# A change to a kernel

A Trainium2 kernel in raw Bass. Each change is traced through the code before it is run; then its result is given, and at the end why.

## The inputs

From the reference program:

~~~python
D_MODEL = 2048
BATCH = 1
SEQ = 512
DEPTH = 2
D_MIX = D_MODEL
SSD_WIDTH = D_MIX // 2
SSD_HEAD_DIM = 64
SSD_HEADS = SSD_WIDTH // SSD_HEAD_DIM
SSD_GROUPS = 2
SSD_STATE = 128
SSD_CONV = 4
SSD_CHUNK = 128
SSD_CONV_DIM = SSD_WIDTH + 2 * SSD_GROUPS * SSD_STATE
CFM_WIDTH = D_MIX // 4
CFM_KERNEL = 31
ATT_WIDTH = D_MIX // 4
ATT_HEAD_DIM = 64
ATT_V_DIM = 2 * ATT_HEAD_DIM
ATT_HEADS = ATT_WIDTH // ATT_V_DIM
Q_BLOCK = 128
ROPE_THETA = 10000.0
EPS = 1e-6
SPLIT_SIZES = (
    SSD_WIDTH,
    SSD_CONV_DIM,
    SSD_HEADS,
    CFM_WIDTH,
    CFM_WIDTH,
    CFM_WIDTH,
    ATT_HEADS * 2 * ATT_HEAD_DIM,
    ATT_HEADS * 2 * ATT_HEAD_DIM,
    ATT_HEADS * ATT_V_DIM,
    ATT_WIDTH,
)
D_IN = 6160
DEPTH_2 = 1
PLE_DIM = 256
ATT_HEADS_2 = 16
ATT_HD = 64
ATT_W = ATT_HEADS_2 * ATT_HD
ROT_DIM = ATT_HD // 4
ROPE_THETA_2 = 500000.0
DILATION_CFG = ((128, 1), (512, 4), (2048, 16))
HG_HEADS = 8
HG_DK = 128
HG_DV = 128
HG_W = HG_HEADS * HG_DV
HG_CHUNK = 64
def setup_inputs(seed=0):
    out = dict(first_inputs(seed))
    for name, value in second_inputs(seed + 1).items():
        if name != "x":
            out[name + "_2"] = value
    return out
def setup_inputs(seed=0):
    import zlib
    import numpy as np
    out = dict(_drawn_inputs(seed))
    spreads = {}
    factors = {'norm_w': 3.254,
     'ssd_conv_b': 3.446,
     'ssd_norm_w': 5.198,
     'cfm_conv_b': 8.0,
     'cfm_ln_w': 8.0,
     'cfm_ln_b': 8.0,
     'att_q_norm_w': 8.0,
     'att_k_norm_w': 8.0,
     'att_lambda_q1': 2.686,
     'att_lambda_k1': 4.326,
     'att_lambda_q2': 5.711,
     'att_lambda_k2': 8.0,
     'att_subln_w': 8.0,
     'lb_fwd_2': 64.0,
     'lb_bwd_2': 64.0,
     'ssd_d': 8.0,
     'g_pre_2': 5.572,
     'g_post_2': 8.0,
     'g_hg_2': 8.0,
     'g_ple_2': 7.817}
    for name, (base, spread) in spreads.items():
        noise = np.random.default_rng([zlib.crc32(name.encode()), seed]).standard_normal(out[name].shape)
        drawn = base * np.exp(spread * noise) if base else spread * noise
        out[name] = __import__('jax').numpy.asarray(drawn.astype(out[name].dtype))
    for name, factor in factors.items():
        out[name] = (out[name] * factor).astype(out[name].dtype)
    return out
~~~

## The kernel

This version passes the check below. Parts that the changes do not touch are left out, as marked.

~~~python
import math
from contextlib import ExitStack
import numpy as np
import concourse.bass as bass
from concourse import mybir
F32 = mybir.dt.float32
F32R = mybir.dt.float32r
I32 = mybir.dt.int32
ALU = mybir.AluOpType
ACT = mybir.ActivationFunctionType
AX = mybir.AxisListType
P = 128
T = 512
D = 2048
KT = D // P
NC = T // P
DEPTH = 2
EPS = 1e-6
SSD_W, SSD_H, SSD_HD = 1024, 16, 64
# ... lines 20 to 28 left out
def _columns(spec):
    at, out = 0, {}
    for name, n in spec:
        out[name] = at
        at += n
    return out, at
PAR1, NPAR1 = _columns([
# ... lines 36 to 42 stand in the diff
NLEV = 6 * 4 * 32
LEVELS = (16, 8, 4, 2, 1, 0)
TWO_PI = 2.0 * math.pi
LOG_FLOOR = -64.0 * math.log(2.0)
PI_PARTS = (6.28125, 0.00193023681640625, 5.066394805908203e-06)
PI_PARTS = PI_PARTS + (TWO_PI - sum(PI_PARTS),)
class Signal:
    def __init__(self, sem, when, step):
        self.sem, self.step, self.value, self.when = sem, step, 0, when
    def inc(self, *event):
        self.value += self.step
        if event:
            self.when[event] = self.value
        return self.sem, self.step
    def mark(self, *event):
        self.when[event] = self.value
    def at(self, *event):
        return self.sem, self.when.get(event, 1)
    def now(self):
        return self.sem, self.value
# ... lines 63 to 65 left out
class Signals:
    def __init__(self, ctx, nc, when):
        def signal(name, step=1):
            return Signal(ctx.enter_context(nc.semaphore(f"s_{name}")), when.setdefault(name, {}), step)
        self.unit, self.pe, self.act, self.dve = signal("unit"), signal("pe"), signal("act"), signal("dve")
        self.hi, self.lo = signal("hi"), signal("lo")
        self.piece = [[signal(f"piece{b}{n}", 16) for n in range(PIECES)] for b in range(2)]
# ... lines 73 to 81 stand in the diff
    if h == 3:
        return [("az", l, 1), ("az", l, 2), ("az", l, 3)]
    return [("k", l, h + 1), ("v", l, h + 1), ("q", l, h + 2) if h < 2 else ("az", l, 0)]
def band_after(i):
    return ([(n, 2, i + 1) for n in ("bq", "bk", "bv", "bg")] if i < 7
# ... lines 87 to 89 left out
def _numbered():
    names = []
    for l in range(DEPTH):
# ... lines 93 to 100 left out
            names += att_after(l, h)
        names += [("wo", l, j) for j in range(KT)]
    for i in range(8):
        names += [(n, 2, i) for n in ("bq", "bk", "bv", "bg")]
# ... lines 105 to 111 stand in the diff
FIRST = {l: [("bc", l, v) for v in range(4)] for l in range(DEPTH)}
FIRST[2] = [(n, 2, 0) for n in ("bq", "bk", "bv", "bg")]
UNSCALED = [name for names in FIRST.values() for name in names]
BY_DVE = frozenset(u for name, u in UNIT.items() if (name[0] == "wo" and name[1] < DEPTH) or name in UNSCALED)
def _banks():
    bank, last, held = {}, {}, {}
    for name, u in UNIT.items():
# ... lines 119 to 124 left out
        elif name in UNSCALED and FIRST[l].index(name) >= 2:
            b = {2: 4, 3: 2}[FIRST[l].index(name)]
        bank[u], last[u], held[b] = b, held.get(b), u
# ... lines 128 to 138 left out
PIECES = 4
PIECE = KT * P // PIECES
CS16 = [slice(k * P, (k + 1) * P) for k in range(KT)]
M31 = CFM_K - 1
CS = [slice(c * P, (c + 1) * P) for c in range(NC)]
# ... lines 144 to 146 left out
def par2(m, name, j=0, n=1):
    return m.par2[:, PAR2[name] + j:PAR2[name] + j + n]
def gain(m, stage):
    return par1(m, "norm_w", 0, KT) if stage < DEPTH else par2(m, "g_pre", 0, KT)
def cols(t, table, name, n):
    return t[:, table[name]:table[name] + n]
def chunks(ap):
    return ap.rearrange("p (c n) -> p c n", n=P)
def flat(ap):
    return ap.rearrange("p a n -> p (a n)")
# ... lines 157 to 160 left out
        self.nc, self.at = nc, (nc.sbuf_base + 31) // 32 * 32
        big = self.tile
        self.xT = big("xT", [P, KT, T])
        self.y = self.xT
        self.h_hi, self.h_lo = big("h_hi", [P, KT, T], F32R), big("h_lo", [P, KT, T], F32R)
        self.w_raw = [big(f"w_raw{b}", [P, KT * P]) for b in range(2)]
        self.w_hi = [big(f"w_hi{b}", [P, KT * P], F32R) for b in range(2)]
        self.w_lo = [big(f"w_lo{b}", [P, KT * P], F32R) for b in range(2)]
        self.con = big("con", [P, NCON])
        self.ident, self.ones, self.tri = (cols(self.con, CON, n, P) for n in ("ident", "ones", "tri"))
        self.pick = cols(self.con, CON, "pick", SSD_H)
        self.sumsq, self.newton = big("sumsq", [P, T]), big("newton", [P, T])
        self.raw_m = [big(f"raw{n}", [P, MARGIN + T]) for n in range(5)]
        self.raw = [r[:, MARGIN:] for r in self.raw_m]
        self.par1, self.par2 = big("par1", [P, NPAR1]), big("par2", [P, NPAR2])
        self.rs_ssd = big("rs_ssd", [P, T])
        self.lqk, self.lam = big("lqk", [P, 2]), big("lam", [P, 4])
        self.lb, self.one_lb, self.less_lb = (big(n, [P, 2, 8]) for n in ("lb", "one_lb", "less_lb"))
        self.bank = [ctx.enter_context(nc.psum_tensor(f"bank{b}", [P, T], F32)) for b in range(8)]
        self.base = self.at
        self.at = SBUF_END - 4 * NCON1
# ... lines 182 to 186 left out
        self.rec, self.last = Recurrent(self), Last(self)
# ... lines 188 to 195 left out
        self.at = self.base
# ... lines 197 to 199 left out
        self.sq = [m.bank[b] for b in (4, 5, 6, 7)]
# ... lines 201 to 204 left out
        self.rs, self.tmp, self.root = m.rs_ssd, m.raw[4], m.bank[6]
# ... lines 206 to 217 left out
        m.at = m.norm.end
# ... lines 219 to 222 left out
        self.parts = m.raw[3]
# ... lines 224 to 230 left out
        self.mu, self.rs, self.tmp = t("mu"), t("rs"), t("tmp")
# ... lines 232 to 240 left out
        m.at = m.cfm.uc_end
        self.wT = [t(f"wT{b}", [P, NC, P]) for b in range(2)]
        m.at = m.cfm.end
# ... lines 244 to 252 left out
        self.sq = [m.bank[2 + b] for b in range(2)]
# ... lines 254 to 260 left out
        m.at = m.norm.end
# ... lines 262 to 269 left out
class Recurrent:
    def __init__(self, m):
# ... lines 272 to 277 left out
        m.at = m.band.low_end
        self.gx = t("gx", [P, 2, T])
        assert m.at <= m.norm.end
        m.at = m.norm.end
# ... lines 282 to 287 left out
        self.diag = weights[:, :].rearrange("p (c n) -> p c n", n=T + P)
        assert m.at >= m.band.end
        self.cum, self.gz = t("cum", [P, 2, NC, P + 1]), t("gz")
class Last:
# ... lines 292 to 315 stand in the diff
    t, bank = nc.tensor, m.bank
    pe, act, dve = s.pe, s.act, s.dve
    def leave(*name):
        pe.mark("fence", *name)
    def begin(u):
        if LAST[u] is not None:
            t.wait_ge(*(dve if LAST[u] in BY_DVE else act).at("evac", LAST[u]))
    def tiles(u, lo, hi):
        b = u % 2
        for k in range(lo, hi):
            if k % (KT // PIECES) == 0:
                t.wait_ge(*s.lo.at(u, k // (KT // PIECES)))
# ... lines 328 to 333 left out
    def unit(name, part=0, parts=1):
        u, size = UNIT[name], KT // parts
        if part == 0:
            begin(u)
        tiles(u, part * size, part * size + size)
# ... lines 339 to 341 left out
    def behind(names, stage, lo, hi, free=None):
        us = [UNIT[name] for name in names]
        if lo == 0:
            for u in us:
                begin(u)
        for k in range(lo, hi):
            if stage is not None:
                t.wait_ge(*dve.at("h_lo", stage, k))
            for u in us:
                mm = tiles(u, k, k + 1)
            if k < KT - 1 and (free is not None or k % 4 == 3):
                mm.then_inc(*pe.inc("free", free, k))
            if k < KT - 1 and k % 4 == 3:
                pe.mark("piece", us[0], k // 4)
    def mean_square(*name):
        t.matmul(bank[2][:, :], m.ones, m.sumsq[:, :], start=True, stop=True).then_inc(*pe.inc("ms", *name))
    def first_pair():
        behind(FIRST[0][0:2], ("raw", 0), 0, KT)
    def norm(stage):
        behind(FIRST[stage][0:2], ("raw", stage), 0, 4)
        t.wait_ge(*dve.at("sumsq", stage - 1, KT - 1))
        mean_square("norm", stage)
        behind(FIRST[stage][0:2], ("raw", stage), 4, KT)
    def ssd(l):
        q = m.ssd
        t.wait_ge(*s.wd.at(l))
        for k in range(0, KT, 4):
            if l == 0 and k == 8:
                t.wait_ge(*s.con.at("con"))
                t.wait_ge(*dve.at("sumsq", "x", KT - 1))
# ... lines 372 to 377 left out
        t.wait_ge(*dve.at("ms", "norm", l))
        behind(FIRST[l][2:4], None, 0, 2, l)
        t.wait_ge(*act.at("dt_parts", l))
        t.matmul(bank[3][0:SSD_H, :], m.pick, q.parts[:, :], start=True, stop=True).then_inc(*pe.inc("dt", l))
        behind(FIRST[l][2:4], None, 2, 4, l)
        t.wait_ge(*dve.at("lqk", l))
        t.matmul(bank[5][:, 0:2], m.ones[0:64, :], m.lqk[0:64, :], start=True, stop=True).then_inc(*pe.inc("lam", l))
# ... lines 385 to 511 left out
    def attention(l):
# ... lines 513 to 524 left out
        def turn(h, qb):
            n = 4 * h + qb
            ps = (bank[3], bank[7])[qb % 2]
# ... lines 528 to 677 left out
    def recurrent():
# ... lines 679 to 722 left out
        def finish(j):
            t.wait_ge(*act.at("osq", 3, j))
            t.matmul(bank[7][:, :], m.ones, q.th[0][:, :], start=True, stop=True).then_inc(*pe.inc("ms", "rec", j))
        def freeing(name, part):
# ... lines 727 to 730 left out
            mm.then_inc(*pe.inc("read", 2, part))
# ... lines 732 to 756 left out
        gate, pair = ("hg", 2, 7), (("wo", 2, 0), ("wo", 2, 1))
        def keep_running(n):
            spare = bank[BANK[UNIT["hg", 2, 6]]]
            t.wait_ge(*act.at("evac", UNIT["hg", 2, 6]))
# ... lines 761 to 779 left out
        behind(pair, ("out", 2), 0, 4)
        combine(7)
        behind(pair, ("out", 2), 4, 6)
        finish(7)
        behind(pair, ("out", 2), 6, KT)
# ... lines 785 to 849 stand in the diff
            norm(l)
        ssd(l)
        conformer(l)
        attention(l)
# ... lines 854 to 858 left out
def scalar_engine(nc, io, m, s):
    a, bank = nc.scalar, m.bank
# ... lines 861 to 865 left out
    def evac(name, dst):
# ... lines 867 to 869 left out
        a.activation(dst, bank[BANK[u]][:, :], ACT.Copy).then_inc(*act.inc("evac", u))
    def rstd(dst, tmp, *name):
        a.wait_ge(*dve.at("ms", *name))
        a.wait_ge(*act.now())
        a.activation(dst, tmp, ACT.Abs_reciprocal_sqrt).then_inc(*act.inc("rs", *name))
    def silu_parts(src, half, th, *name):
        a.wait_ge(*act.now())
        a.activation(half, src, ACT.Copy, scale=0.5).then_inc(*act.inc())
        a.wait_ge(*act.now())
        a.activation(th, src, ACT.Tanh, scale=0.5).then_inc(*act.inc("silu", *name))
    def keep_x(stage, j):
        if j % 4 == 3:
            at = slice(j - 3, j + 1)
            a.dma_start(io["xs"][at, :, :].rearrange("a p n -> p a n"), m.xT[:, at, :]).then_inc(*s.xs.inc("x", stage))
    def fetch_x(stage):
        for n in range(4):
            at = slice(4 * n, 4 * n + 4)
            a.wait_ge(*dve.at("h_lo", ("out", stage), 4 * n + 3))
            kept = io["x"] if stage == 0 else io["xs"]
            a.dma_start(m.xT[:, at, :], kept[at, :, :].rearrange("a p n -> p a n")).then_inc(*s.xr[n].inc(stage))
    def round_y(stage, lo, hi):
        a.wait_ge(*act.now())
        a.activation(flat(m.h_hi[:, lo:hi, :]), flat(m.y[:, lo:hi, :]), ACT.Copy).then_inc(*act.inc("h_hi", stage, lo))
    def raw_hi(stage, j, src):
        a.wait_ge(*act.now())
        a.activation(m.h_hi[:, j, :], src, ACT.Copy, scale=gain(m, stage)[:, j:j + 1]).then_inc(*act.inc("h_hi", ("raw", stage), j))
    def first_pair():
        q = m.first
        a.dma_start(m.par1[:, :], io["par1"][0, :, :]).then_inc(*s.par.inc(0))
        a.wait_ge(*dve.at("zeroed"))
        a.activation(m.newton[:, 0:1], m.sumsq[:, 0:1], ACT.Square).then_inc(*act.inc())
        a.wait_ge(*s.par.at(0))
        def square(n):
            if n >= 4:
                a.wait_ge(*dve.at("sumsq", "x", n - 4))
            a.wait_ge(*act.now())
            a.activation(q.sq[n % 4][:, :], m.xT[:, n, :], ACT.Square).then_inc(*act.inc("squared", n))
        for n in range(KT):
# ... lines 908 to 910 left out
            if n == 2:
                a.dma_start(m.con[:, :], io["con"]).then_inc(*s.con.inc("con"))
            if n == 6:
                a.dma_start(m.ssd.wd[:, :, :], io["wdt"][0, :, :, :]).then_inc(*s.wd.inc(0))
# ... lines 915 to 918 left out
        a.dma_start(m.con1[:, :], io["con1"]).then_inc(*s.con1.inc("con1"))
# ... lines 920 to 942 left out
        a.activation(z, z, ACT.Exp, scale=-1.0).then_inc(*act.inc("dt_z", l))
# ... lines 944 to 1044 left out
    def conformer(l):
        q = m.cfm
        fence("cfm", l)
        def gate(c):
            a.wait_ge(*act.at("evac", UNIT["g", l, c]))
            if c:
                a.wait_ge(*dve.at("up", l, c - 1))
            a.wait_ge(*act.now())
            a.activation(q.th[:, :], m.raw[1], ACT.Tanh, scale=0.5).then_inc(*act.inc())
            a.wait_ge(*act.now())
            a.activation(q.tmp[:, :], m.raw[0], ACT.Copy, scale=0.5).then_inc(*act.inc("gate", l, c))
# ... lines 1056 to 1073 left out
        sq = (q.th, q.tmp)
# ... lines 1075 to 1087 left out
        for p in range(2):
# ... lines 1089 to 1094 left out
            a.activation(flat(q.th4[:, 2 * p:2 * p + 2, :]), flat(q.uc[:, 2 * p:2 * p + 2, :]), ACT.Tanh,
                         scale=0.5).then_inc(*act.inc("uth", l, p))
# ... lines 1097 to 1114 left out
        for at in (0, 64):
            for dst, src in ((at, at + 32), (at + 32, at)):
                a.dma_start(q.tq[n][dst:dst + 32, :], q.uq[n][src:src + 32, :]).then_inc(*s.half[n].inc("att", l, h))
    def attention(l):
# ... lines 1119 to 1124 left out
        def gate(h):
            if h >= 2:
                a.wait_ge(*dve.at("gated", l, h - 2))
            a.wait_ge(*act.now())
            a.activation(q.tq[h % 2][:, :], m.raw[(3, 0, 1, 2)[h]], ACT.Tanh, scale=0.5).then_inc(*act.inc("silu", "az", l, h))
        def scores(h, qb):
# ... lines 1131 to 1133 left out
            for c in range(2):
                a.wait_ge(*act.now())
                a.activation(q.sc[b][c][:, 0:w], q.sc[b][c][:, 0:w], ACT.Exp, scale=0.125, bias=sm[:, 2 + c:3 + c],
                             accum_out=sm[:, 4 + c:5 + c]).then_inc(*act.inc("exp", l, n))
# ... lines 1138 to 1251 left out
    def banded():
# ... lines 1253 to 1287 left out
        def scores(n):
            sm, sc = q.sm[n % 2], q.sc[n % 2]
            a.wait_ge(*dve.at("max", 2, n))
            for hh in range(2):
                a.wait_ge(*act.now())
                a.activation(sc[hh][:, :], sc[hh][:, :], ACT.Exp, scale=0.125, bias=sm[:, 2 + hh:3 + hh],
                             accum_out=sm[:, 4 + hh:5 + hh]).then_inc(*act.inc("exp", 2, n))
# ... lines 1295 to 1325 left out
    def recurrent():
# ... lines 1327 to 1382 left out
        def output(j):
            a.wait_ge(*pe.at("o", 3, j))
            a.wait_ge(*act.now())
            a.activation(m.y[:, 8 + j, :], bank[2][:, :], ACT.Copy).then_inc(*act.inc("oT", 3, j))
# ... lines 1387 to 1389 left out
            a.activation(q.th[0][:, :], m.y[:, 8 + j, :], ACT.Square).then_inc(*act.inc("osq", 3, j))
        def rstd_ln(j):
            a.wait_ge(*dve.at("ms", "rec", j))
            a.wait_ge(*act.now())
            a.activation(q.th[0][:, :], q.th[1][:, :], ACT.Ln).then_inc(*act.inc())
        def rstd_exp(j):
            a.wait_ge(*act.now())
            a.activation(q.th[0][:, :], q.th[0][:, :], ACT.Exp, scale=-0.5).then_inc(*act.inc("rs", "rec", j))
# ... lines 1398 to 1449 left out
        a.wait_ge(*dve.at("gated", 3, 6))
        round_y(stage, 12, KT - 1)
        rstd(q.th[0][:, :], q.th[1][:, :], "rec", 7)
        a.wait_ge(*dve.at("gated", 3, 7))
        round_y(stage, KT - 1, KT)
        fetch_x(2)
# ... lines 1456 to 1472 stand in the diff
            a.activation(m.h_hi[:, j, :], m.xT[:, j, :], ACT.Copy).then_inc(*act.inc("h_hi", "post", j))
        def turned_x(j):
# ... lines 1475 to 1493 stand in the diff
            if j >= 2:
                a.wait_ge(*dve.at("sumsq", 2, j - 2))
            a.wait_ge(*act.now())
            a.activation(q.sq[j % 2][:, :], bank[BANK[u]][:, :], ACT.Square).then_inc(*act.inc("zsq", j))
            a.wait_ge(*act.now())
            a.activation(q.z[:, j, :], bank[BANK[u]][:, :], ACT.Copy, scale=par2(m, "g_post", j)).then_inc(*act.inc("evac", u))
# ... lines 1500 to 1549 stand in the diff
        conformer(l)
        attention(l)
        out_product(l)
    banded()
    recurrent()
    last()
def vector_engine(nc, m, s):
    v, bank = nc.vector, m.bank
# ... lines 1558 to 1562 left out
    def rstd_sum(tmp, src, scale, *name):
        v.wait_ge(*dve.now())
        v.tensor_scalar(tmp, src, scale, EPS, ALU.mult, ALU.add).then_inc(*dve.inc("ms", *name))
    def rstd(dst, tmp, *name):
        v.wait_ge(*act.at("rs", *name))
        v.wait_ge(*dve.now())
        v.tensor_tensor(m.newton[:, :], dst, dst, ALU.mult).then_inc(*dve.inc())
        v.wait_ge(*dve.now())
        v.scalar_tensor_tensor(m.newton[:, :], m.newton[:, :], -0.5, tmp, ALU.mult, ALU.mult).then_inc(*dve.inc())
        v.wait_ge(*dve.now())
        v.scalar_tensor_tensor(dst, m.newton[:, :], 1.5, dst, ALU.add, ALU.mult).then_inc(*dve.inc("rstd", *name))
        v.wait_ge(*dve.now())
    def add_square(sq, *name):
        v.wait_ge(*dve.now())
        v.tensor_tensor(m.sumsq[:, :], m.sumsq[:, :], sq, ALU.add).then_inc(*dve.inc(*name))
    def zero_sumsq():
        v.wait_ge(*dve.now())
        v.memset(m.sumsq[:, :], 0.0).then_inc(*dve.inc())
# ... lines 1581 to 1584 left out
    def low(stage, j, src):
        v.wait_ge(*act.at("h_hi", stage, j))
        v.wait_ge(*dve.now())
        v.tensor_tensor(m.h_lo[:, j, :], src, m.h_hi[:, j, :].bitcast(F32), ALU.subtract).then_inc(
            *dve.inc("h_lo", stage, j))
    def low_flat(stage, lo, hi, y=m.y, rounded=None):
        v.wait_ge(*act.at("h_hi", stage, lo if rounded is None else rounded))
        v.wait_ge(*dve.now())
        v.tensor_tensor(flat(m.h_lo[:, lo:hi, :]), flat(y[:, lo:hi, :]), flat(m.h_hi[:, lo:hi, :]).bitcast(F32), ALU.subtract).then_inc(
# ... lines 1594 to 1596 left out
    def first_pair():
        q = m.first
        v.memset(m.sumsq[:, :], 0.0).then_inc(*dve.inc("zeroed"))
# ... lines 1600 to 1612 left out
    def raw_low(stage, j):
        v.wait_ge(*act.at("h_hi", ("raw", stage), j))
        v.wait_ge(*dve.now())
        v.scalar_tensor_tensor(m.h_lo[:, j, :], m.xT[:, j, :], gain(m, stage)[:, j:j + 1], m.h_hi[:, j, :].bitcast(F32), ALU.mult,
                               ALU.subtract).then_inc(*dve.inc("h_lo", ("raw", stage), j))
    def root(stage):
# ... lines 1619 to 1642 left out
            v.tensor_tensor(m.raw[n], bank[BANK[u]][:, :], m.norm.rs[:, :], ALU.mult).then_inc(*dve.inc("evac", u))
# ... lines 1644 to 1807 left out
        for n, at in enumerate(order):
# ... lines 1809 to 1823 left out
    def conformer(l):
# ... lines 1825 to 1860 left out
        sq = (q.th, q.tmp)
# ... lines 1862 to 1907 left out
    def attention(l):
# ... lines 1909 to 1941 left out
        def gate(h):
            y, b = m.y[:, 12 + h, :], h % 2
            v.wait_ge(*act.at("silu", "az", l, h))
            v.wait_ge(*dve.now())
            v.scalar_tensor_tensor(q.uq[b][:, :], q.tq[b][:, :], 1.0, m.raw[(3, 0, 1, 2)[h]], ALU.add, ALU.mult).then_inc(
                *dve.inc())
            v.wait_ge(*dve.now())
            v.scalar_tensor_tensor(y, y, 0.5, q.uq[b][:, :], ALU.mult, ALU.mult).then_inc(*dve.inc("gated", l, h))
# ... lines 1950 to 1997 left out
            v.tensor_tensor(m.xT[:, j, :], bank[BANK[u]][:, :], m.xT[:, j, :], ALU.add).then_inc(*dve.inc("evac", u))
# ... lines 1999 to 2033 left out
        inc, exc = slice(1, P + 1), slice(0, P)
# ... lines 2035 to 2081 left out
        for part in PI_PARTS:
# ... lines 2083 to 2139 left out
    def recurrent():
# ... lines 2141 to 2174 left out
        def blocks(j):
# ... lines 2176 to 2184 left out
            v.tensor_reduce(q.near[:, :], q.small[:, :, :].rearrange("p l x -> p x l"), AX.X, ALU.add).then_inc(*dve.inc("near", j))
        def mean(j):
            v.wait_ge(*pe.at("ms", "rec", j))
            rstd_sum(q.th[1][:, :], bank[7][:, :], 0.25 / P, "rec", j)
        def finish(j):
# ... lines 2190 to 2192 left out
            v.scalar_tensor_tensor(y, y, par2(m, "g_hg"), q.th[0][:, :], ALU.mult, ALU.mult).then_inc(*dve.inc("o", 3, j))
        def open_gate(j):
            rec_twice_silu(q.gz[:, :], m.raw[4], m.sumsq[:, :], "hg", j)
        def gate(j):
            y = m.y[:, 8 + j, :]
            v.wait_ge(*dve.now())
            v.scalar_tensor_tensor(y, y, 0.25, q.gz[:, :], ALU.mult, ALU.mult).then_inc(*dve.inc("gated", 3, j))
# ... lines 2200 to 2246 left out
        gate(7)
        low(stage, KT - 1, m.y[:, KT - 1, :])
    def last():
        q = m.last
        fence("last")
        zero_sumsq()
# ... lines 2253 to 2296 stand in the diff
        conformer(l)
        attention(l)
        out_product(l)
    banded()
    recurrent()
    last()
def pool_engine(nc, m, s):
    g = nc.gpsimd
    def split(u, n):
        b, part = u % 2, slice(n * PIECE, (n + 1) * PIECE)
        g.tensor_scalar(m.w_hi[b][:, part], m.w_raw[b][:, part], 1.0, 1.0, ALU.mult, ALU.mult).then_inc(*s.hi.inc(u, n))
        g.wait_ge(*s.hi.at(u, n))
        g.tensor_tensor(m.w_lo[b][:, part], m.w_raw[b][:, part], m.w_hi[b][:, part].bitcast(F32), ALU.subtract).then_inc(
# ... lines 2310 to 2315 left out
    while u < N_UNITS:
# ... lines 2317 to 2320 left out
        for n in range(PIECES):
            if behind_pair and n < PIECES - 1:
                g.wait_ge(*s.pe.at("piece", u - 2, n))
            elif u - 1 in OUT_PAIR and n < PIECES - 1:
                g.wait_ge(*s.pe.at("read", OUT_PAIR[u - 1], n))
            elif n == 0 or behind_pair or u - 1 in OUT_PAIR:
                g.wait_ge(*s.unit.at(us[-1] - 2))
# ... lines 2328 to 2333 stand in the diff
        nc.sync.dma_start(m.xT[:, lo:hi, :], io["x"][lo:hi, :, :].rearrange("a p n -> p a n")).then_inc(*s.x[b].inc("x"))
    def pieces(n):
        for u in range(2):
            at = slice(n * PIECE, (n + 1) * PIECE)
            nc.sync.dma_start(m.w_raw[u][:, at], io["wall"][u, :, at]).then_inc(*s.piece[u][n].inc("w"))
# ... lines 2339 to 2346 left out
    pieces(3)
    for u in range(2, N_UNITS):
        b = u % 2
        nc.sync.wait_ge(*s.lo.at(u - 2, PIECES - 1))
# ... lines 2351 to 2357 stand in the diff
    with ExitStack() as ctx:
        m, s = Memory(ctx, nc), Signals(ctx, nc, when)
        sync_engine(nc, io, m, s)
        pool_engine(nc, m, s)
        tensor_engine(nc, m, s)
        scalar_engine(nc, io, m, s)
        vector_engine(nc, m, s)
def _constants():
# ... lines 2366 to 2386 left out
    for h in LEVELS:
        m = (s == t) if h == 0 else ((s // (2 * h) == t // (2 * h)) & (s // h != t // h))
        lev.append(np.tile(m.astype(f), (1, 4)))
# ... lines 2390 to 2396 left out
def _units(w):
    k, n = w.shape
    return w.reshape(KT, P, n // P, P).transpose(2, 1, 0, 3).reshape(n // P, P, KT * P)
def _layout(a):
    f = np.float32
    parts = []
    for l in range(DEPTH):
# ... lines 2404 to 2414 left out
        for h in range(4):
            parts += [four[n][j:j + 1] for n, _, j in att_after(l, h)]
        parts.append(_units(a["w_out"][l]))
    w = a["w_in_2"][0]
    nine = [_units(w[:, 1024 * n:1024 * (n + 1)]) for n in range(9)]
    for j in range(8):
        parts += [s[j:j + 1] for s in nine[:4]]
    of = {"hq": nine[4], "hf": nine[5], "hb": nine[6], "hv": nine[7], "hg": nine[8]}
# ... lines 2423 to 2429 stand in the diff
        wdt[l, :, :, 0:SSD_H] = a["w_in"][l][:, COL_DT:COL_DT + SSD_H].reshape(KT, P, SSD_H).transpose(1, 0, 2)
    cols = lambda v: v.reshape(-1, P).T
    par1 = np.zeros((DEPTH, P, NPAR1), f)
    for l in range(DEPTH):
        def put(name, v):
            par1[l, :v.shape[0], PAR1[name]:PAR1[name] + v.shape[1]] = v
        put("norm_w", cols(a["norm_w"][l]))
# ... lines 2437 to 2444 left out
        put("qn", np.tile(a["att_q_norm_w"][l], 2)[:, None])
        put("kn", np.tile(a["att_k_norm_w"][l], 2)[:, None])
        put("subln", a["att_subln_w"][l][:, None])
        put("dt_bias", a["ssd_dt_bias"][l][:, None])
        put("a_log", a["ssd_a_log"][l][:, None])
        put("lq", np.stack([a["att_lambda_q1"][l], a["att_lambda_q2"][l]], 1))
        put("lk", np.stack([a["att_lambda_k1"][l], a["att_lambda_k2"][l]], 1))
# ... lines 2452 to 2462 stand in the diff
    a = {n: np.asarray(v) for n, v in inputs.items()}
    a["lbf"], a["lbb"] = a["lb_fwd_2"], a["lb_bwd_2"]
    arrays = {n: np.ascontiguousarray(v) for n, v in _layout(a).items()}
    def program(when):
        nc = bacc.Bacc("TRN2", target_bir_lowering=False, num_devices=1, dynamic_dma_scratch_size=1024)
        io = {n: nc.dram_tensor(f"in_{n}", v.shape, mybir.dt.from_np(v.dtype), kind="ExternalInput").ap()
              for n, v in arrays.items()}
        io["out"] = nc.dram_tensor("out", (T, D), F32, kind="ExternalOutput").ap()
        io["xs"] = nc.dram_tensor("x_scratch", (KT, P, T), F32).ap()
        io["acs"] = nc.dram_tensor("acs_scratch", (SSD_H, T), F32).ap()
# ... lines 2473 to 2479 left out
~~~

## The check

Each version is built for the chip and then run in the instruction-level simulator with its race detector on. The run must end, and the outputs must be finite and agree with the reference within bounds. A version can fail by a data race, a semaphore race, a deadlock, NaN or inf, wrong values, a read of memory that it has not written, or a refusal by the build. The simulator fills memory that was never written with NaN and refuses most reads of bytes that still belong to an earlier tile. The race detector takes semaphore waits and drains, with what follows from them, as order. Queue order serves between TensorE's matmuls and transposes, except in the row-tile case below; on another engine it does not order a compute instruction's write after an earlier compute instruction's read, whatever the distance. It also counts as data races, when nothing orders them, two engines on one PSUM bank and 32-partition quadrant, reads included; two matmuls from different row tiles of one tiling mode into one bank and quadrant; and two Pool instructions in which different Q7 cores both read or both write the same 16 partitions, the cores being counted from each operand's start partition. A wait on an engine's compute instruction covers its earlier compute instructions. Most reads of SBUF or PSUM bytes last written under another tensor's name are refused, padding included.

## Change 1, to the kernel above

~~~diff
--- before.py
+++ after.py
@@ -36,7 +36,7 @@
     ("norm_w", KT), ("conv_w", N_CONV * SSD_K), ("conv_b", N_CONV), ("d", 8), ("ssd_norm_w", 8),
     ("cfm_w", 4 * CFM_K), ("cfm_b", 4), ("ln_w", 4), ("ln_b", 4), ("qn", 1), ("kn", 1), ("subln", 1),
     ("dt_bias", 1), ("a_log", 1), ("lq", 2), ("lk", 2), ("lam_init", 1), ("one_minus", 1)])
-PAR2, NPAR2 = _columns([("g_pre", KT), ("g_post", KT), ("g_ple", KT), ("g_hg", 1), ("lbf", 16), ("lbb", 16)])
+PAR2, NPAR2 = _columns([("g_pre", KT), ("g_post", KT), ("g_hg", 1), ("lbf", 16), ("lbb", 16)])
 CON, NCON = _columns([("ident", P), ("ones", P), ("tri", P), ("pick", SSD_H)])
 CON1, NCON1 = _columns([("blk", P), ("cos", T), ("sin", T), ("causal", T)])
 CON2, NCON2 = _columns([("band", 896), ("inv", 1)])
@@ -73,9 +73,10 @@
         self.half = [signal(f"half{n}", 16) for n in "qk"]
         self.raw = [signal(f"raw{b}", 16) for b in range(2)]
         self.con, self.con1, self.par, self.wd, self.pos, self.p = (signal(n, 16) for n in ("con", "con1", "par", "wd", "pos", "p"))
+        self.gple, self.pool = signal("gple", 16), signal("pool")
         self.par2 = signal("par2", 16)
         self.acs, self.abc, self.xs = (signal(n, 16) for n in ("acs", "abc", "xs"))
-        self.wpp, self.out = ([signal(f"{n}{b}", 16) for b in range(2)] for n in ("wpp", "out"))
+        self.out = [signal(f"out{b}", 16) for b in range(2)]
         self.x = [signal(f"x{b}", 16) for b in range(len(X_PARTS))]
         self.xr = [signal(f"xr{b}", 16) for b in range(4)]
 def att_after(l, h):
@@ -105,7 +106,7 @@
     names += [(n, 2, 0) for n in ("hf", "hb", "hq", "hv")]
     for j in range(8):
         names += rec_after(j)
-    names += [("wo", 2, j) for j in range(KT)] + [("pg", 2, j) for j in range(KT)]
+    names += [("wo", 2, j) for j in range(KT)] + [("e", 2, n) for n in range(2)] + [("pg", 2, j) for j in range(KT)]
     return {name: u for u, name in enumerate(names)}
 UNIT = _numbered()
 N_UNITS = len(UNIT)
@@ -292,24 +293,26 @@
     def __init__(self, m):
         t = m.stage("last")
         self.z = t("z", [P, KT, T])
-        self.yo = t("yo", [P, 4, T])
+        self.phi, self.plo = (t(n, [P, 2, T], F32R) for n in ("phi", "plo"))
+        top = m.at
+        m.at -= 16 * T
+        self.gple = t("gple", [P, 4, T])
+        assert m.at == top
         self.early = t("early", [P, 8, T])
-        self.pin = self.early[:, 0:4, 0:2 * P]
-        self.rs, self.tmp = t("rs"), m.raw[4]
-        self.sums, self.root, self.step = (t(n, [P, 2 * NC]) for n in ("sums", "root", "step"))
+        self.rs, self.tmp, self.post = t("rs"), m.raw[4], m.bank[2]
+        self.sums, self.root, self.step = t("sums", [P, NC, NC]), t("root", [P, NC]), t("step", [P, 2 * NC])
+        self.part, self.power = t("part", [P, NC]), t("power", [P, 1])
         self.sq = [m.bank[4 + b] for b in range(2)]
-        self.pT = m.raw[0:2]
-        self.w = [self.yo[:, 2 * b:2 * b + 2, :] for b in range(2)]
-        self.gate = [self.yo[:, b, :] for b in range(2)]
-        self.gained = [self.yo[:, 2 + b, :] for b in range(2)]
-        self.e = [self.early[:, j, :] for j in range(8)] + [self.z[:, 3, :], m.raw[2], m.raw[3], self.z[:, 7, :]]
-        self.e += [m.rs_ssd[:, :], m.newton[:, :], m.raw[4], self.rs[:, :]]
-    def turned(self, j):
-        return self.z[:, j // 4:KT:4, j % 4 * P:j % 4 * P + P]
+        self.junk = m.bank[3]
+        self.p = m.raw[0:2]
+        self.e = [self.early[:, j, :] for j in range(8)] + m.raw[0:4] + [m.rs_ssd[:, :], self.rs[:, :], m.raw[4], m.newton[:, :]]
 EARLY_BANK = (3, 6, 7)
-FREED_BY = {8: 3, 11: 7, 13: 0, 14: 0, 15: KT - 1}
-def product_bank(j):
-    return EARLY_BANK[j % 3] if j < 8 else 2 + j % 2
+GATE_BANK = (0, 1, 4, 5)
+SCRATCH_E = 13
+def gate_done(s, n, c):
+    return s.unit.at(UNIT["pg", 2, 4 * n + 3]) if c == NC - 1 else s.pe.at("gate", n, c)
+def product_done(s, j):
+    return s.unit.at(UNIT["e", 2, j // 8]) if j % 8 == 7 else s.pe.at("e", j)
 def ssd_after(l, i):
     return [(n, l, j) for j in (i + 1, i + 5) for n in ("x", "z")] if i < 3 else [("a", l, 0), ("g", l, 0)]
 def tensor_engine(nc, m, s):
@@ -785,65 +788,59 @@
     def last():
         q = m.last
         leave("last")
-        for j in range(2, 8):
-            unit(("wo", 2, j))
-        t.wait_ge(*s.p.at("p"))
-        for k in range(2):
-            for c in range(NC):
-                mm = t.transpose(bank[2 + k][:, CS[c]], q.pin[:, c, CS[k]], m.ident)
-            mm.then_inc(*pe.inc("pt", k))
-        for j in range(8, KT):
+        for j in range(2, KT):
             unit(("wo", 2, j))
         def product(j):
-            bk = product_bank(j)
-            if j % 4 == 0:
-                t.wait_ge(*s.wpp[j // 4 % 2].at(j // 4))
+            u, n, c, ps = UNIT["e", 2, j // 8], j // 4, j % 4, bank[EARLY_BANK[j % 3]]
             if j == 0:
-                t.wait_ge(*act.at("pT", 1))
+                t.wait_ge(*dve.at("p_lo"))
             elif j < 3:
                 t.wait_ge(*act.at("evac", UNIT["wo", 2, 13 + j]))
-            elif j == 8:
-                t.wait_ge(*dve.at("ms", "post"))
             else:
-                t.wait_ge(*act.at("e", j - 2 if j > 9 else j - 3))
+                t.wait_ge(*act.at("e", j - 3))
+            if c == 0:
+                t.wait_ge(*s.lo.at(u, 2 * (n % 2) + 1))
             for k in range(2):
-                mm = t.matmul(bank[bk][:, :], q.w[j // 4 % 2][:, k, CS[j % 4]], q.pT[k], start=(k == 0), stop=(k == 1))
-            mm.then_inc(*pe.inc("wpp", j))
+                at = slice((2 * (n % 2) + k) * T, (2 * (n % 2) + k) * T + T)
+                for h, w in ((q.phi, m.w_lo[u % 2]), (q.plo, m.w_hi[u % 2]), (q.phi, m.w_hi[u % 2])):
+                    mm = t.matmul(ps[:, :], h[:, k, CS[c]], w[:, at], start=(k == 0 and w is m.w_lo[u % 2]),
+                                  stop=(k == 1 and h is q.phi and w is m.w_hi[u % 2]))
+            mm.then_inc(*(s.unit.inc(u) if j % 8 == 7 else pe.inc("e", j)))
+        def gate_part(n, v, r, c):
+            u, k = UNIT["pg", 2, 4 * n + v], 4 * v + r
+            at = slice(r * T, r * T + T)
+            for h, w in ((m.h_hi, m.w_lo[u % 2]), (m.h_lo, m.w_hi[u % 2]), (m.h_hi, m.w_hi[u % 2])):
+                mm = t.matmul(bank[GATE_BANK[c]][:, :], h[:, k, CS[c]], w[:, at], start=(k == 0 and w is m.w_lo[u % 2]),
+                              stop=(k == KT - 1 and h is m.h_hi and w is m.w_hi[u % 2]))
+            if c == NC - 1 and r == 3:
+                mm.then_inc(*s.unit.inc(u))
+            elif k == KT - 1:
+                mm.then_inc(*pe.inc("gate", n, c))
         def turn_back(k):
-            t.wait_ge(*(act.at("turned", "x", k - 2) if k >= 2 else act.at("e", 7 - 2 * k)))
+            t.wait_ge(*(act.at("turned", "x", k - 2) if k >= 2 else act.at("e", 13 + k)))
             for c in range(NC):
                 mm = t.transpose(bank[6 + k % 2][:, CS[c]], m.xT[:, k, CS[c]], m.ident)
             mm.then_inc(*pe.inc("turned", "x", k))
-        def turn_gated(j):
-            t.wait_ge(*act.at("gained", j))
-            if j < 2:
-                t.wait_ge(*act.at("turned", "x", KT - 2 + j))
-            else:
-                t.wait_ge(*act.at("turned", "z", j - 2))
-            for c in range(NC):
-                mm = t.transpose(bank[6 + j % 2][:, CS[c]], q.gained[j % 2][:, CS[c]], m.ident)
-            mm.then_inc(*pe.inc("turned", "z", j))
         product(0)
         product(1)
         t.wait_ge(*dve.at("sumsq", 2, KT - 1))
         mean_square("post")
-        for j in range(2, 8):
+        for j in range(2, KT):
             product(j)
         for k in range(KT):
-            behind((("pg", 2, 0), ("pg", 2, 1)), "post", k, k + 1)
+            t.wait_ge(*s.lo.at(UNIT["pg", 2, k // 4], k % 4))
+            t.wait_ge(*dve.at("h_lo", "post", k))
+            for c in range(NC):
+                gate_part(0, k // 4, k % 4, c)
             turn_back(k)
-            if k % 2:
-                product(8 + k // 2)
-        for j in range(2, KT):
-            unit(("pg", 2, j), 0, 2)
-            turn_gated(j - 2)
-            unit(("pg", 2, j), 1, 2)
-        turn_gated(KT - 2)
-        t.wait_ge(*dve.at("sumsq", 3, KT - 1))
-        for c in range(NC):
-            mm = t.matmul(bank[2][:, 2 * c:2 * c + 2], m.sumsq[:, CS[c]], m.ones[:, 0:2], start=True, stop=True)
-        mm.then_inc(*pe.inc("ms", "ple"))
-        turn_gated(KT - 1)
+        for n in range(1, NC):
+            for v in range(NC):
+                t.wait_ge(*s.lo.at(UNIT["pg", 2, 4 * n + v], PIECES - 1))
+                for c in range(NC):
+                    if v == 0:
+                        t.wait_ge(*dve.at("gated", n - 1, c))
+                    for r in range(4):
+                        gate_part(n, v, r, c)
     first_pair()
     for l in range(DEPTH):
         if l:
@@ -1456,17 +1453,16 @@
     def last():
         q = m.last
         fence("last")
-        a.dma_start(q.pin, io["p"].rearrange("(c p) d -> p c d", p=P)).then_inc(*s.p.inc("p"))
-        def load_wpp(n):
-            a.dma_start(q.w[n % 2], io["wpp"][:, :, n * T:(n + 1) * T]).then_inc(*s.wpp[n % 2].inc(n))
+        for k in range(2):
+            a.dma_start(q.p[k], io["p"][k, :, :]).then_inc(*s.p.inc("p"))
         def root_table():
             a.activation(q.step[:, :], m.ones[:, 0:2 * NC], ACT.Abs_reciprocal_sqrt).then_inc(*act.inc())
         def keep_product(j):
-            a.wait_ge(*pe.at("wpp", j))
-            if j in FREED_BY:
-                a.wait_ge(*dve.at("x", FREED_BY[j]))
-            a.wait_ge(*act.now())
-            a.activation(q.e[j], bank[product_bank(j)][:, :], ACT.Copy).then_inc(*act.inc("e", j))
+            a.wait_ge(*product_done(s, j))
+            if j >= SCRATCH_E:
+                a.wait_ge(*dve.at("x", 0))
+            a.wait_ge(*act.now())
+            a.activation(q.e[j], bank[EARLY_BANK[j % 3]][:, :], ACT.Copy).then_inc(*act.inc("e", j))
         def post_hi(j):
             a.wait_ge(*dve.at("x", j))
             a.wait_ge(*act.now())
@@ -1475,19 +1471,24 @@
             a.wait_ge(*pe.at("turned", "x", j))
             a.wait_ge(*act.now())
             a.activation(m.xT[:, j, :], bank[6 + j % 2][:, :], ACT.Copy).then_inc(*act.inc("turned", "x", j))
-        def turned_z(j):
-            a.wait_ge(*pe.at("turned", "z", j))
-            a.wait_ge(*act.now())
-            a.activation(q.turned(j), chunks(bank[6 + j % 2][:, :]), ACT.Copy).then_inc(*act.inc("turned", "z", j))
-        load_wpp(0)
-        load_wpp(1)
+        def gate(n, c):
+            a.wait_ge(*gate_done(s, n, c))
+            a.wait_ge(*act.now())
+            a.activation(bank[GATE_BANK[c]][:, :], bank[GATE_BANK[c]][:, :], ACT.Sigmoid).then_inc(*act.inc("gate", n, c))
+            a.wait_ge(*dve.at("gated", n, c))
+            a.wait_ge(*act.now())
+            a.activation(q.junk[:, :], q.e[4 * n + c], ACT.Square, accum_out=q.sums[:, c, n:n + 1]).then_inc(*act.inc("psq", n, c))
+        def rooted(c):
+            a.wait_ge(*s.pool.at("root", c))
+            a.wait_ge(*act.now())
+            a.activation(q.z[:, 4 * c + 3, :], q.z[:, 4 * c + 3, :], ACT.Copy, scale=q.root[:, c:c + 1]).then_inc(*act.inc("rooted", c))
         for j in range(KT):
             u = UNIT["wo", 2, j]
             if j == 8:
+                a.wait_ge(*s.p.at("p"))
                 for k in range(2):
-                    a.wait_ge(*pe.at("pt", k))
                     a.wait_ge(*act.now())
-                    a.activation(q.pT[k], bank[2 + k][:, :], ACT.Copy).then_inc(*act.inc("pT", k))
+                    a.activation(q.phi[:, k, :], q.p[k], ACT.Copy).then_inc(*act.inc("p_hi"))
             if j == KT - 1:
                 root_table()
             a.wait_ge(*s.unit.at(u))
@@ -1500,50 +1501,42 @@
         keep_product(0)
         keep_product(1)
         rstd(q.rs[:, :], q.tmp, "post")
-        keep_product(2)
-        keep_product(3)
-        load_wpp(2)
+        for j in range(2, 8):
+            keep_product(j)
         post_hi(0)
-        keep_product(4)
+        keep_product(8)
         post_hi(1)
-        keep_product(5)
-        keep_product(6)
+        keep_product(9)
+        keep_product(10)
         post_hi(2)
-        keep_product(7)
-        load_wpp(3)
-        for j in range(3, KT):
-            post_hi(j)
-            turned_x(j - 3)
-            if j % 2 == 0:
-                keep_product(6 + j // 2)
-        turned_x(KT - 3)
-        turned_x(KT - 2)
-        keep_product(KT - 2)
-        turned_x(KT - 1)
-        keep_product(KT - 1)
-        for j in range(KT):
-            b, u = j % 2, UNIT["pg", 2, j]
-            if j >= 3:
-                turned_z(j - 3)
-            if j >= 2:
-                a.wait_ge(*dve.at("gated", j - 2))
-            a.wait_ge(*s.unit.at(u))
-            a.wait_ge(*act.now())
-            a.activation(q.gate[b], bank[u % 2][:, :], ACT.Sigmoid).then_inc(*act.inc("evac", u))
-            a.wait_ge(*dve.at("gated", j))
-            if j >= 2:
-                a.wait_ge(*dve.at("sumsq", 3, j - 2))
-            a.wait_ge(*act.now())
-            a.activation(q.sq[b][:, :], q.e[j], ACT.Square).then_inc(*act.inc("psq", j))
-            if j >= 2:
-                a.wait_ge(*pe.at("turned", "z", j - 2))
-            a.wait_ge(*act.now())
-            a.activation(q.gained[b], q.e[j], ACT.Copy, scale=par2(m, "g_ple", j)).then_inc(*act.inc("gained", j))
-        turned_z(KT - 3)
-        root_table()
-        rstd(q.root[:, :], q.sums[:, :], "ple")
-        turned_z(KT - 2)
-        turned_z(KT - 1)
+        keep_product(11)
+        keep_product(12)
+        post_hi(3)
+        keep_product(13)
+        keep_product(14)
+        post_hi(4)
+        keep_product(15)
+        a.dma_start(flat(q.gple[:, :, :]), io["gple"].partition_broadcast(P)).then_inc(*s.gple.inc("gple"))
+        post_hi(5)
+        post_hi(6)
+        for k in range(7, KT):
+            turned_x(k - 7)
+            post_hi(k)
+        a.wait_ge(*act.now())
+        a.activation(q.step[:, :], m.ones[:, 0:2 * NC], ACT.Sigmoid).then_inc(*act.inc())
+        for k in range(KT - 7, KT):
+            turned_x(k)
+        for n in range(NC - 1):
+            for c in range(NC):
+                gate(n, c)
+        gate(NC - 1, 0)
+        gate(NC - 1, 1)
+        rooted(0)
+        gate(NC - 1, 2)
+        rooted(1)
+        gate(NC - 1, 3)
+        rooted(2)
+        rooted(3)
     first_pair()
     for l in range(DEPTH):
         ssd(l)
@@ -2253,44 +2246,61 @@
         for j in range(KT):
             v.wait_ge(*act.at("zsq", j))
             add_square(q.sq[j % 2][:, :], "sumsq", 2, j)
+            if j == 8:
+                v.wait_ge(*act.at("p_hi"))
+                for k in range(2):
+                    v.wait_ge(*dve.now())
+                    v.tensor_tensor(q.plo[:, k, :], q.p[k], q.phi[:, k, :].bitcast(F32), ALU.subtract).then_inc(*dve.inc("p_lo"))
         v.wait_ge(*pe.at("ms", "post"))
         rstd_sum(q.tmp, bank[2][:, :], 1.0 / D, "post")
-        rstd(q.rs[:, :], q.tmp, "post")
+        v.wait_ge(*act.at("rs", "post"))
+        v.wait_ge(*dve.now())
+        v.tensor_tensor(m.newton[:, :], q.rs[:, :], q.rs[:, :], ALU.mult).then_inc(*dve.inc())
+        v.wait_ge(*dve.now())
+        v.scalar_tensor_tensor(m.newton[:, :], m.newton[:, :], -0.5, q.tmp, ALU.mult, ALU.mult).then_inc(*dve.inc())
+        v.wait_ge(*dve.now())
+        v.scalar_tensor_tensor(q.post[:, :], m.newton[:, :], 1.5, q.rs[:, :], ALU.add, ALU.mult).then_inc(*dve.inc())
         for j in range(KT + 1):
             if j < KT:
                 v.wait_ge(*act.at("evac", UNIT["wo", 2, j]))
                 v.wait_ge(*dve.now())
-                v.tensor_tensor(q.z[:, j, :], q.z[:, j, :], q.rs[:, :], ALU.mult).then_inc(*dve.inc())
+                v.tensor_tensor(q.z[:, j, :], q.z[:, j, :], q.post[:, :], ALU.mult).then_inc(*dve.inc())
                 if j % 4 == 0:
                     v.wait_ge(*s.xr[j // 4].at(2))
                 v.wait_ge(*dve.now())
                 v.tensor_tensor(m.xT[:, j, :], m.xT[:, j, :], q.z[:, j, :], ALU.add).then_inc(*dve.inc("x", j))
             if j:
                 low("post", j - 1, m.xT[:, j - 1, :])
-        v.wait_ge(*pe.at("ms", "post"))
-        zero_sumsq()
-        for j in range(KT):
-            v.wait_ge(*act.at("evac", UNIT["pg", 2, j]))
-            v.wait_ge(*act.at("e", j))
-            v.wait_ge(*dve.now())
-            v.tensor_tensor(q.e[j], q.gate[j % 2], q.e[j], ALU.mult).then_inc(*dve.inc("gated", j))
-            v.wait_ge(*act.at("psq", j))
-            add_square(q.sq[j % 2][:, :], "sumsq", 3, j)
-        v.wait_ge(*pe.at("ms", "ple"))
-        rstd_sum(q.sums[:, :], bank[2][:, 0:2 * NC], 1.0 / D, "ple")
-        v.wait_ge(*act.at("rs", "ple"))
-        v.wait_ge(*dve.now())
-        v.tensor_tensor(q.step[:, :], q.root[:, :], q.root[:, :], ALU.mult).then_inc(*dve.inc())
-        v.wait_ge(*dve.now())
-        v.scalar_tensor_tensor(q.step[:, :], q.step[:, :], -0.5, q.sums[:, :], ALU.mult, ALU.mult).then_inc(*dve.inc())
-        v.wait_ge(*dve.now())
-        v.scalar_tensor_tensor(q.root[:, :], q.step[:, :], 1.5, q.root[:, :], ALU.add, ALU.mult).then_inc(*dve.inc())
-        v.wait_ge(*act.at("turned", "z", KT - 1))
-        for c in range(NC):
-            row, x = flat(q.z[:, 4 * c:4 * c + 4, :]), m.xT[:, :, CS[c]]
-            v.wait_ge(*dve.now())
-            v.scalar_tensor_tensor(chunks(row), chunks(row), q.root[:, 2 * c:2 * c + 1], x, ALU.mult, ALU.add).then_inc(
-                *dve.inc("final", c))
+        def gated(n, c):
+            v.wait_ge(*act.at("gate", n, c))
+            v.wait_ge(*act.at("e", 4 * n + c))
+            v.wait_ge(*dve.now())
+            v.tensor_tensor(q.e[4 * n + c], bank[GATE_BANK[c]][:, :], q.e[4 * n + c], ALU.mult).then_inc(*dve.inc("gated", n, c))
+        def gained(n, c):
+            v.wait_ge(*s.gple.at("gple"))
+            v.wait_ge(*dve.now())
+            v.tensor_tensor(q.z[:, 4 * c + n, :], q.e[4 * n + c], q.gple[:, n, :], ALU.mult).then_inc(*dve.inc())
+        def final(c):
+            row, x = flat(q.z[:, 4 * c:4 * c + 3, :]), m.xT[:, 0:12, CS[c]]
+            v.wait_ge(*s.pool.at("root", c))
+            v.wait_ge(*act.at("turned", "x", KT - 1))
+            v.wait_ge(*dve.now())
+            v.scalar_tensor_tensor(chunks(row), chunks(row), q.root[:, c:c + 1], x, ALU.mult, ALU.add).then_inc(*dve.inc("final", c))
+        for n in range(NC - 1):
+            for c in range(NC):
+                gated(n, c)
+                gained(n, c)
+        v.wait_ge(*act.at("psq", NC - 2, NC - 1))
+        v.wait_ge(*dve.now())
+        v.tensor_reduce(q.part[:, :], q.sums[:, :, 0:3], AX.X, ALU.add).then_inc(*dve.inc("part"))
+        gated(NC - 1, 0)
+        gated(NC - 1, 1)
+        final(0)
+        gated(NC - 1, 2)
+        final(1)
+        gated(NC - 1, 3)
+        final(2)
+        final(3)
     first_pair()
     for l in range(DEPTH):
         ssd(l)
@@ -2328,6 +2338,27 @@
             for b in us:
                 split(b, n)
         u += len(us)
+    q, n = m.last, NC - 1
+    def add(c):
+        g.wait_ge(*s.act.at("rooted", c))
+        g.wait_ge(*s.act.at("turned", "x", KT - 1))
+        row = chunks(q.z[:, 4 * c + n, :])
+        g.tensor_tensor(row, row, m.xT[:, 12:16, CS[c]], ALU.add).then_inc(*s.pool.inc("final", c))
+    g.memset(q.power[:, :], -0.5).then_inc(*s.pool.inc())
+    g.wait_ge(*s.pool.now())
+    g.wait_ge(*s.gple.at("gple"))
+    for c in range(NC):
+        g.wait_ge(*s.dve.at("gated", n, c))
+        g.tensor_tensor(q.z[:, 4 * c + n, :], q.e[4 * n + c], q.gple[:, n, :], ALU.mult).then_inc(*s.pool.inc("gained", c))
+        g.wait_ge(*s.act.at("psq", n, c))
+        g.tensor_scalar(q.root[:, c:c + 1], q.sums[:, c, n:n + 1], q.part[:, c:c + 1], 1.0 / D, ALU.add, ALU.mult).then_inc(*s.pool.inc())
+        g.wait_ge(*s.pool.now())
+        g.tensor_scalar(q.root[:, c:c + 1], q.root[:, c:c + 1], EPS, None, ALU.add).then_inc(*s.pool.inc())
+        g.wait_ge(*s.pool.now())
+        g.tensor_tensor(q.root[:, c:c + 1], q.root[:, c:c + 1], q.power[:, :], ALU.pow).then_inc(*s.pool.inc("root", c))
+        if c:
+            add(c - 1)
+    add(n)
 def sync_engine(nc, io, m, s):
     def x_part(b):
         lo, hi = X_PARTS[b]
@@ -2351,7 +2382,9 @@
         nc.sync.dma_start(m.w_raw[b][:, :], io["wall"][u, :, :]).then_inc(*s.raw[b].inc(u))
     for c in range(NC):
         nc.sync.wait_ge(*s.dve.at("final", c))
-        nc.sync.dma_start(io["out"][CS[c], :], flat(m.last.z[:, 4 * c:4 * c + 4, :])).then_inc(*s.out[c % 2].inc(c))
+        nc.sync.dma_start(io["out"][CS[c], 0:3 * T], flat(m.last.z[:, 4 * c:4 * c + 3, :])).then_inc(*s.out[0].inc(c))
+        nc.sync.wait_ge(*s.pool.at("final", c))
+        nc.sync.dma_start(io["out"][CS[c], 3 * T:], m.last.z[:, 4 * c + 3, :]).then_inc(*s.out[1].inc(c))
     for b in range(2):
         nc.sync.wait_ge(*s.out[b].now())
 def build(nc, io, when):
@@ -2423,7 +2456,9 @@
     parts += [of[n][0:1] for n in ("hf", "hb", "hq", "hv")]
     for j in range(8):
         parts += [of[n][k:k + 1] for n, _, k in rec_after(j)]
-    parts += [_units(a["w_out_2"][0]), _units(a["w_pg_2"][0])]
+    parts.append(_units(a["w_out_2"][0]))
+    parts.append(a["w_pp_2"][0].reshape(2, P, 2, 2, T).transpose(2, 1, 3, 0, 4).reshape(2, P, KT * P))
+    parts.append(a["w_pg_2"][0].reshape(4, 4, P, 4, T).transpose(3, 0, 2, 1, 4).reshape(KT, P, KT * P))
     wall = np.concatenate(parts, 0)
     wdt = np.zeros((DEPTH, P, KT, 32), f)
     for l in range(DEPTH):
@@ -2452,11 +2487,11 @@
         init = 0.8 - 0.6 * math.exp(-0.3 * l)
         put("lam_init", np.full((P, 1), init, f))
         put("one_minus", np.full((P, 1), 1.0 - init, f))
-    par2 = np.concatenate([cols(a[n][0]) for n in ("g_pre_2", "g_post_2", "g_ple_2", "g_hg_2")] +
+    par2 = np.concatenate([cols(a[n][0]) for n in ("g_pre_2", "g_post_2", "g_hg_2")] +
                           [a[n].reshape(2, 8, P).transpose(2, 0, 1).reshape(P, 16) for n in ("lbf", "lbb")], 1)
     con, con1, con2, con3 = _constants()
     return {"x": a["x"][0].T.reshape(KT, P, T), "wall": wall, "wdt": wdt, "par1": par1, "par2": par2, "con": con, "con1": con1, "con2": con2, "con3": con3,
-            "pos": a["positions_2"], "p": a["p_2"][0, 0], "wpp": a["w_pp_2"][0].reshape(2, P, D).transpose(1, 0, 2)}
+            "pos": a["positions_2"], "p": a["p_2"][0, 0].T.reshape(2, P, T), "gple": a["g_ple_2"][0]}
 def kernel(**inputs):
     import concourse.bacc as bacc
     from concourse.bass_utils import run_bass_kernel_spmd as run
~~~

### Trace

1. Diff by hunk.
 - PAR2 drops `g_ple` (16 columns).
 - Signals gain `gple` (DMA, step 16) and `pool` (step 1). `wpp` goes; `out` is kept.
 - Unit list: two `("e", 2, n)` units stand before the 16 `pg` units.
 - `Last`: `phi`/`plo`, with `gple` over the same bytes; `post` = bank 2, `junk` = bank 3; new `sums`, `root`, `part`, `power`; a new `e` list; `GATE_BANK` 0, 1, 4, 5.
 - TensorE `last()`: products and gates with tokens on partitions. The pair `behind(pg)` and the transposes of the gated rows go.
 - ScalarE `last()`: loads p into `raw[0:2]`, in-place sigmoid, `psq` with `accum_out`, `rooted`.
 - VectorE `last()`: `p_lo`, `gated(n, c)`, `gained`, `final`.
 - Pool: a tail with `pow` and adds.
 - Sync: two output DMAs per c.
 - Host: new layouts of `w_pp`, `w_pg`, `p` and `gple`.

2. Layouts. `w_pg` reshaped (4,4,P,4,T) and transposed (3,0,2,1,4) gives unit 4n+v with column block r, so the row block is 4v+r; `gate_part` uses `k = 4 * v + r` and `at = r*T`. `w_pp` gives unit j//8 with column block 2*(n%2)+k, as `product` slices it. A piece is 16*128/4 = 512 columns = T, so `s.lo.at(u, 2 * (n % 2) + 1)` covers both blocks. Values agree.

3. Does `gple` overwrite `phi`/`plo` too early? `phi` and `plo` take 8T bytes each, together 16T, which is what `m.at -= 16 * T` takes back. The gple DMA follows `keep_product(15)`, whose `product_done(s, 15)` is the unit count of the last product matmul. TensorE completes matmuls in order, and product 0 waited `dve.at("p_lo")`, which covers VectorE's reads. Ordered.

4. Scratch for `e`. e[8] and e[9] are `raw[0]` and `raw[1]`, which held p. `keep_product(8)` comes after product 8, which is behind the `p_lo` wait. e[13], e[14], e[15] are `rs`, `raw[4]`, `newton`; with `SCRATCH_E = 13` they wait `dve.at("x", 0)`, after the last Newton read. The first write of p into `raw` follows ScalarE's waits on `gated 3 7` and on the last `h_lo`, in `fetch_x(2)`.

5. Banks. Products use 3, 6, 7. Product 13 is in 6 and 14 in 7, and `turn_back(k)` for k < 2 waits `act.at("e", 13 + k)`. Gates enter banks 0, 1, 4, 5 after `evac` of wo 15 and `sumsq 2 15`. On the next n, `dve.at("gated", n - 1, c)` precedes the start. Bank 3 as `junk` is written only after ScalarE evacuated product 15. The accumulation groups sit one per bank, `start` on the first matmul only; the Trainium skill's PSUM page says `first_mm` clears bits for its own bank, so no group clears another's.

6. Pool weight splitting after the removed pair: whether the left-out lines still treat pg 0 and 1 as a pair is not printed. This remains undecided.

7. New events: does each name stay unique on its semaphore? `Signal.inc` does `self.when[event] = self.value`, keyed only by the event tuple and per semaphore; `at` returns `self.when.get(event, 1)`. A repeated tuple keeps the last value.
 - VectorE attention: `*dve.inc("gated", l, h)` with l = 0, 1 and h = 0..3.
 - VectorE recurrent: `*dve.inc("gated", 3, j)`.
 - New in `last`: `*dve.inc("gated", n, c)` with n = 0..3 and c = 0..3.
 The tuples ("gated", 0, 0..3), ("gated", 1, 0..3) and ("gated", 3, 0..3) are now used twice on `dve`. The old code used the one-index `("gated", j)` here, which collided with nothing. Likewise ScalarE's conformer has `act.inc("gate", l, c)` and the new `act.inc("gate", n, c)` repeats it for n = 0, 1.

8. Does the order of construction hide this? `build` runs sync, pool, tensor, scalar, then vector. ScalarE's waits on `dve` are emitted before VectorE's increments of the same build, so a correct value can come only from the `when` of an earlier build. That table holds the final entries, written by `last`, since `last()` is built after the layers. The driver lines after `def program(when)` are left out, but any filled table has this content.

9. Run layer 0. In `attention(0)`, ScalarE `gate(2)` executes `a.wait_ge(*dve.at("gated", l, h - 2))`, the tuple ("gated", 0, 0). The value returned is the dve count after `gated(0, 0)` in `last`, thousands of increments after the one meant. VectorE's `gate(2)` waits `act.at("silu", "az", l, h)`, which ScalarE issues only after that wait. VectorE cannot reach `last`: ScalarE is held for VectorE and VectorE for ScalarE.

10. An earlier meeting point: ScalarE's conformer `gate(c)` for c ≥ 1 waits `dve.at("up", l, c - 1)`. VectorE's wait for `act.at("gate", 0, c)` is in left-out lines; if it is there, it uses the overwritten late value, as vector is built after scalar, and layer 0 would stop there already. Either place is a hang, and the printed attention wait suffices alone.

11. Remaining places. Pool operands `z`, `e`, `gple`, `sums`, `root`, `power` are all SBUF. `part` is written before `gated 3 0`, which Pool waits for. `final(c)` and Pool's `add(c)` touch disjoint columns of `z`, and Sync waits for both. Nothing else is certain.

12. Weighing: the wait in step 9 is too high on every schedule and is reached in layer 0, long before the new tail runs. The waits too high cause no race before that point, since they only delay. The unseen pairing of step 6 would come later. The forecast is a deadlock through reused event names.

Verdict before the run: it deadlocks (chance of passing: 4 in 100).

### Result

The version deadlocked.

~~~text
DeadlockException: Deadlock detected!
simulate(): machine quiescent with 13 timeline(s) still parked — deadlock:
  Core 0: ACT waits for DVE, DVE waits for ACT.
  Core 0: ACT is stuck at I-20155 (EventSemaphore, just before kernel.py:1050): s_dve (Sem103) is 277 and must be >= 278. DVE I-24632 (TensorScalarPtr, kernel.py:1826) would add 1, but comes 1 instruction after I-24631, where DVE is stuck; 1938 more instructions would add to it.
  Core 0: DVE is stuck at I-24631 (EventSemaphore, just before kernel.py:1826): s_act (Sem102) is 230 and must be >= 1441. ACT I-20156 (Activation, kernel.py:1050) would add 1, but comes 1 instruction after I-20155, where ACT is stuck; 1245 more instructions would add to it.
  Core 0: PL is stuc
~~~

## Trying a fix

Steps 7 and 10 name this fault. `s_act` at 230 needs 1441, the new tail's `("gate", 0, 0)` count: 230 + 1 + 1245 = 1476, and 1476 - 36 + 1 = 1441. ScalarE awaits 278, `"up"`. Unique names must cure `gate` and step 9's `gated`. The PL line is cut.

~~~diff
--- before.py
+++ after.py
@@ -839,5 +839,5 @@
                 for c in range(NC):
                     if v == 0:
-                        t.wait_ge(*dve.at("gated", n - 1, c))
+                        t.wait_ge(*dve.at("ple_gated", n - 1, c))
                     for r in range(4):
                         gate_part(n, v, r, c)
@@ -1475,6 +1475,6 @@
             a.wait_ge(*gate_done(s, n, c))
             a.wait_ge(*act.now())
-            a.activation(bank[GATE_BANK[c]][:, :], bank[GATE_BANK[c]][:, :], ACT.Sigmoid).then_inc(*act.inc("gate", n, c))
-            a.wait_ge(*dve.at("gated", n, c))
+            a.activation(bank[GATE_BANK[c]][:, :], bank[GATE_BANK[c]][:, :], ACT.Sigmoid).then_inc(*act.inc("ple_gate", n, c))
+            a.wait_ge(*dve.at("ple_gated", n, c))
             a.wait_ge(*act.now())
             a.activation(q.junk[:, :], q.e[4 * n + c], ACT.Square, accum_out=q.sums[:, c, n:n + 1]).then_inc(*act.inc("psq", n, c))
@@ -2273,8 +2273,8 @@
                 low("post", j - 1, m.xT[:, j - 1, :])
         def gated(n, c):
-            v.wait_ge(*act.at("gate", n, c))
+            v.wait_ge(*act.at("ple_gate", n, c))
             v.wait_ge(*act.at("e", 4 * n + c))
             v.wait_ge(*dve.now())
-            v.tensor_tensor(q.e[4 * n + c], bank[GATE_BANK[c]][:, :], q.e[4 * n + c], ALU.mult).then_inc(*dve.inc("gated", n, c))
+            v.tensor_tensor(q.e[4 * n + c], bank[GATE_BANK[c]][:, :], q.e[4 * n + c], ALU.mult).then_inc(*dve.inc("ple_gated", n, c))
         def gained(n, c):
             v.wait_ge(*s.gple.at("gple"))
@@ -2349,5 +2349,5 @@
     g.wait_ge(*s.gple.at("gple"))
     for c in range(NC):
-        g.wait_ge(*s.dve.at("gated", n, c))
+        g.wait_ge(*s.dve.at("ple_gated", n, c))
         g.tensor_tensor(q.z[:, 4 * c + n, :], q.e[4 * n + c], q.gple[:, n, :], ALU.mult).then_inc(*s.pool.inc("gained", c))
         g.wait_ge(*s.act.at("psq", n, c))
~~~

The layers keep their own `gate` and `gated` counts, and every printed producer and waiter of the tail's `gate` on `act` and `gated` on `dve` moves to the new names together. No count, space or instruction changes. What remains is what the hang hid: the undecided Pool pairing of step 6, a collision of `psq` or of the `pe` names with a left-out line, and the untested tail itself. The printed orders there hold, so passing is more likely than not. Chance of passing: 77 in 100.

The patched version passed the check.

The run confirms that with `ple_gate` and `ple_gated` the hang is gone and no second fault shows in the simulator; it was not run on a chip. The patch cures the fault and gives up nothing of the change. "No count, space or instruction changes" is loose in a way that matters: the increments stay, but the counts that the layers' waits look up do change. No run tested the two renames separately.

## Why change 1 failed

The rule comes from the code: `Signal.inc` keeps one count per tuple and semaphore, so when a tuple is used again its last count replaces the earlier one, and every wait looked up after that, in this build or from its table in a later one, gets the last count unless the earlier event has been recorded anew. Before the change, the tail's one-index `("gated", j)` and its `("evac", u)`, keyed by unit, could not equal a layer's three-part tuple. A chip would hang too: engines order themselves only through semaphores, and neither count could be reached.

The trace in hindsight. The forecast of a deadlock was right. Step 7 decided it; step 10 named the place where the run stopped, resting on a left-out DVE wait that the 1441 now confirms. Step 9 is false in "thousands of increments after the one meant": DVE's total is 277 + 1 + 1938 = 2216, 33 increments run from the first `gated` of `last` to the end, so that one is 2184, and the meant count lies above 278, fewer than 1906 away. Its attention hang was not run, because the conformer stopped first, but the wait would be too high there as well. For the same reason step 12 is false where it says that the wait of step 9 "is reached in layer 0". Step 6's pairing doubt rested on left-out lines; the patched version passes in the simulator.

To carry over. When a change adds named events to a table that keeps one count per tuple and semaphore, compare each new tuple, with its index values, against every other `inc` and `mark` on the same semaphore, whether it is built before or after.
